# A change to a kernel

A Trainium2 kernel in raw Bass. Each change is traced through the code before it is run; then its result is given, and at the end why.

## The inputs

From the reference program:

~~~python
D_MODEL = 1024
BATCH = 1
SEQ = 1024
DEPTH = 1
CONV_DIM = D_MODEL
CONV_KERNEL = 31
POOL_DIM = D_MODEL
POOL_WINDOWS = (2, 4, 8, 16)
N_POOL_GROUPS = len(POOL_WINDOWS)
POOL_GROUP_DIM = POOL_DIM // N_POOL_GROUPS
POOL_OUT_GROUP_DIM = D_MODEL // N_POOL_GROUPS
D_FF = 2816
FFN_KERNEL = 3
IN_COLS = 2 * CONV_DIM + POOL_DIM + 2 * D_MODEL
EPS = 1e-6
kernel_name = "hybrid_gated_conformer_pool_block"
_drawn_inputs = setup_inputs
def setup_inputs(seed: int = 0) -> dict:
    key = jax.random.key(seed)
    ks = jax.random.split(key, 20)
    f32 = jnp.float32
    nrm = lambda k, shape: jax.random.normal(k, shape, f32)
    L, D = DEPTH, D_MODEL
    return {
        "x": nrm(ks[0], (BATCH, SEQ, D)),
        "w_in": nrm(ks[1], (L, D, IN_COLS)) * D ** -0.5,
        "b_in": nrm(ks[2], (L, IN_COLS)) * 0.02,
        "conv_dw_w": nrm(ks[3], (L, CONV_KERNEL, CONV_DIM)) * CONV_KERNEL ** -0.5,
        "conv_dw_b": nrm(ks[4], (L, CONV_DIM)) * 0.02,
        "conv_ln_g": 1.0 + 0.05 * nrm(ks[5], (L, CONV_DIM)),
        "conv_ln_b": 0.02 * nrm(ks[6], (L, CONV_DIM)),
        "conv_w_out": nrm(ks[7], (L, CONV_DIM, D)) * CONV_DIM ** -0.5,
        "pool_w": nrm(ks[8], (L, N_POOL_GROUPS, POOL_GROUP_DIM, POOL_OUT_GROUP_DIM)) * POOL_GROUP_DIM ** -0.5,
        "pool_scale": 1.0 + 0.05 * nrm(ks[9], (L, D)),
        "mix_w_out": nrm(ks[10], (L, D, D)) * D ** -0.5,
        "norm_mix": 1.0 + 0.05 * nrm(ks[11], (L, D)),
        "ffn_w_up": nrm(ks[12], (L, D, 2 * D_FF)) * D ** -0.5,
        "ffn_dw_w": nrm(ks[13], (L, FFN_KERNEL, 2 * D_FF)) * FFN_KERNEL ** -0.5,
        "ffn_dw_b": nrm(ks[14], (L, 2 * D_FF)) * 0.02,
        "ffn_w_down": nrm(ks[15], (L, D_FF, D)) * D_FF ** -0.5,
        "norm_ffn": 1.0 + 0.05 * nrm(ks[16], (L, D)),
        "norm_final": 1.0 + 0.05 * nrm(ks[17], (D,)),
    }
def setup_inputs(seed=0):
    import zlib
    import numpy as np
    out = dict(_drawn_inputs(seed))
    spreads = {}
    factors = {'b_in': 6.445,
     'conv_dw_b': 4.413,
     'conv_ln_g': 2.858,
     'conv_ln_b': 8.0,
     'ffn_dw_b': 4.066,
     'pool_scale': 3.492,
     'norm_ffn': 2.711}
    for name, (base, spread) in spreads.items():
        noise = np.random.default_rng([zlib.crc32(name.encode()), seed]).standard_normal(out[name].shape)
        drawn = base * np.exp(spread * noise) if base else spread * noise
        out[name] = __import__('jax').numpy.asarray(drawn.astype(out[name].dtype))
    for name, factor in factors.items():
        out[name] = (out[name] * factor).astype(out[name].dtype)
    return out
~~~

## The kernel

This version passes the check below. Parts that the changes do not touch are left out, as marked.

~~~python
EPS = 1e-6
P = 128
SEQ = 1024
HALF = SEQ // 2
DM = 1024
KT = DM // P
TAPS = 31
PAD = TAPS - 1
WINDOWS = (2, 4, 8, 16)
NG = len(WINDOWS)
WPAD = max(WINDOWS)
D_FF = 2816
FT = D_FF // P
CH = 8 * P
CHUNK_PAIRS = 2
# ... lines 16 to 23 stand in the diff
NPAR = _n
START = tuple((x[0], int(x[1])) for x in (
# ... lines 26 to 30 left out
CHUNK, TURN = {}, {}
# ... lines 32 to 35 left out
        TURN[_kind, _i] = sum(2 if k == "m" else 1 for k, _ in TURN)
N_PAIRS, T_PAIRS = CHUNK["a", PAIR0] - 2 * PAIR0, TURN["a", PAIR0] - 2 * PAIR0
N_OUT = 5 * KT
N_MIX = N_OUT + KT
N_FFN = N_MIX + KT
UPC = 2 * CHUNK_PAIRS
DNC = 2
# ... lines 43 to 49 stand in the diff
    import concourse.bass as bass
    from concourse import mybir
    from contextlib import ExitStack
    f32, f32r = mybir.dt.float32, mybir.dt.float32r
# ... lines 54 to 59 stand in the diff
            return ctx.enter_context(nc.sbuf_tensor(name, [P, cols], dt))
        def two_views(name_f32, name_f32r, cols):
# ... lines 62 to 64 left out
        def sem(name):
            return ctx.enter_context(nc.semaphore(name))
        def sems(*names):
            return [sem(n) for n in names]
        TS = KT * SEQ
        h_hi, h_lo = sb("h_hi", TS, f32r), sb("h_lo", TS, f32r)
        res = sb("res", TS)
        cv, cv_r = two_views("cv", "cv_r", TS)
        ga, ga_r = two_views("ga", "ga_r", TS)
        raw = sb("raw", 2 * CH)
        w_hi, w_lo = sb("w_hi", 2 * CH, f32r), sb("w_lo", 2 * CH, f32r)
# ... lines 76 to 84 stand in the diff
        def bank(n, a=0, b=HALF):
            return ps[:, n * HALF + a:n * HALF + b]
        def tile(t, i, a=0, b=SEQ):
            return t[:, bass.ds(i * SEQ + a, b - a)]
        def span(h):
            return h * HALF, (h + 1) * HALF
        def par1(name, i):
            return par[:, bass.ds(i + _cols[name], 1)]
        csum = tmp[:, 2 * GLW:2 * GLW + SEQ]
        sgb = tmp[:, 2 * GLW + SEQ:2 * GLW + 2 * SEQ]
# ... lines 95 to 110 stand in the diff
        pw_raw = res[:, 4 * SEQ:6 * SEQ]
        pp_hi = [ga_r[:, i * SEQ:(i + 1) * SEQ] for i in range(2)]
        pp_lo = [ga_r[:, (2 + i) * SEQ:(3 + i) * SEQ] for i in range(2)]
# ... lines 114 to 141 stand in the diff
                eng.wait_ge(s, v)
        def out_of(turn):
            return 2 * turn + 2
        @block.sync
        def _(sp):
            x_s, x_d = res[:, :].rearrange("p (k n) -> p k n", k=KT), xT.rearrange("(k p) n -> p k n", p=P)
            for h in range(2):
                for q in range(2):
# ... lines 150 to 158 stand in the diff
                    sp.dma_start(raw[:, s * CH:(s + 1) * CH],
                                 wstream[bass.ds((2 * i + s) * P, P), :]).then_inc(raw_loaded[s], 16)
            o_d = outT.rearrange("(k p) n -> p k n", p=P)
# ... lines 162 to 178 stand in the diff
                pool.sem_inc(split_go, 1)
                r, hi, lo = (t[:, s * CH:(s + 1) * CH] for t in (raw, w_hi, w_lo))
                pool.tensor_scalar(hi, r, 1.0, 0.0, ALU.mult, ALU.add).then_inc(w_hi_done, 1)
                pool.wait_ge(w_hi_done, n + 1)
                pool.tensor_tensor(lo, r, hi.bitcast(f32), ALU.subtract).then_inc(w_split, 1)
            def beside(what, i):
# ... lines 185 to 202 left out
                if what == "w":
# ... lines 204 to 206 left out
                    pool.tensor_scalar(pw_hi[i % 2], r, 1.0, 0.0, ALU.mult, ALU.add).then_inc(pw_hi_done, 1)
                    pool.wait_ge(pw_hi_done, i + 1)
                    pool.tensor_tensor(pw_lo[i % 2], r, pw_hi[i % 2].bitcast(f32), ALU.subtract).then_inc(pw_lo_done, 1)
# ... lines 210 to 263 stand in the diff
                    act.wait_ge(*((s1_half, turn + 1) if h == 0 else (second, second_val)))
                    hold(turn)
# ... lines 266 to 275 left out
                read_out(turn, w_used, n + 1, tile(cv, c), ACT.Sigmoid, bias=par1("b_in", KT + c))
            def gate_a(c, turn, n):
                read_out(turn, w_used, n + 1, tile(ga, c), ACT.Sigmoid, bias=par1("b_in", 3 * KT + c))
            def gate_b(c, turn, n):
                wait(act, gb_done, c)
                if isinstance(c, int) and c == 0:
                    act.wait_ge(p_mean, 2 * NG)
                read_out(turn, w_used, n + 1, sgb, ACT.Sigmoid, bias=par1("b_in", 4 * KT + c))
# ... lines 284 to 293 left out
                    read_out(turn + m, pool_mm, 2 * g + m + 1, tile(res, 2 * g + m), ACT.Copy, scale=par1("scale", 2 * g + m))
# ... lines 295 to 305 left out
            def gate_pair(c):
                gate_a(c, 2 * c + T_PAIRS, 2 * c + N_PAIRS)
                gate_b(c, 2 * c + T_PAIRS + 1, 2 * c + N_PAIRS + 1)
            with act.Fori(PAIR0, MEAN_AT) as c:
                gate_pair(c)
            def ln_squares(c0, c1):
                for c in range(c0, c1):
                    act.wait_ge(ln["d"], c + 1)
                    wait(act, ln["sum"], c - 1)
                    act.activation(sq[c % 2], tile(cv, c), ACT.Square).then_inc(ln["sq"], 1)
            ln_squares(0, 4)
# ... lines 317 to 333 stand in the diff
            with act.Fori(0, KT // 2) as i:
                for j in range(2):
                    act.wait_ge(co_m, 2 * i + j + 1)
                    act.activation(tile(cv_r, 2 * i + j), tile(res, 2 * i + j), ACT.Copy).then_inc(co_hi, 1)
# ... lines 338 to 351 stand in the diff
                    act.activation(tile(h_hi, k, *span(h)), nt[k % 4], ACT.Copy).then_inc(n2[h]["hi"], 1)
            def up(p, s, gs, n, dn_need):
# ... lines 354 to 360 left out
                act.activation(acc_b[s], slot(2 * s + 1), ACT.Identity, bias=par1("ffn_b", p + FT), scale=par1("ffn_w", (p + FT) * 3 + 2)).then_inc(f_accb, 1)
                act.wait_ge(f_g, p + 1)
# ... lines 363 to 369 stand in the diff
                n = N_FFN + UPC + 12 * i
# ... lines 371 to 375 left out
            with act.Fori(1, STEPS // 2) as i:
# ... lines 377 to 432 stand in the diff
            for t in px + pst:
                dve.memset(t[:, 0:WPAD], 0.0).then_inc(pads, 1)
            dve.wait_ge(pads, 7)
            def conv(c, between=(), at=None):
                base = c * (TAPS - 1)
# ... lines 438 to 445 left out
                        dve.tensor_scalar(acc, glu(c, t), w, par1("conv_b", c), ALU.mult, ALU.add).then_inc(conv_tap, 1)
# ... lines 447 to 460 left out
            def pool_mean(g):
                w = WINDOWS[g]
                for j in range(2):
                    dve.wait_ge(s1_out, out_of(TURN["p", 2 * g + j]))
                    src, d, n = px[j], 1, 0
                    while d < w:
                        added(dve.tensor_tensor(pst[n][:, WPAD:], src[:, WPAD:], src[:, WPAD - d:WPAD - d + SEQ], ALU.add))
                        src, d, n = pst[n], 2 * d, 1 - n
# ... lines 469 to 475 left out
            for c in range(2, 5):
                pool_mean(c - 1)
# ... lines 478 to 487 stand in the diff
                if k == 0:
                    dve.tensor_copy(csum, sq[0]).then_inc(summed, 1)
                else:
                    dve.tensor_tensor(csum, csum, sq[k % 2], ALU.add).then_inc(summed, 1)
            for c in range(KT):
                centre(c)
# ... lines 494 to 504 stand in the diff
                    dve.tensor_tensor(tile(h_lo, c, *span(h)), tile(cv, c, *span(h)), tile(h_hi, c, *span(h)).bitcast(f32),
                                      ALU.subtract).then_inc(z_lo, 1)
            dve.wait_ge(s1_out, out_of(TURN["a", KT - 1]))
            dve.wait_ge(gb_done, KT)
            with dve.Fori(0, KT // 2) as i:
                for j in range(2):
# ... lines 511 to 513 left out
                    dve.wait_ge(co_a, m + 1)
                    dve.tensor_tensor(tile(res, m), tile(ga, m), tile(res, m), ALU.add).then_inc(co_m, 1)
# ... lines 516 to 535 stand in the diff
                    dve.wait_ge(started, p + 1)
                    for d, s_done in ((1, first_tap), (2, done)):
# ... lines 538 to 546 left out
            def down(q, n):
                for m in range(KT):
                    if m % 4 == 3:
                        dve.wait_ge(w_used, n + m // 4 + 1)
                    else:
# ... lines 552 to 558 stand in the diff
                n = N_FFN + UPC + 12 * i
# ... lines 560 to 569 left out
            def last_add(h, m):
                dve.wait_ge(x2_mm, h * KT + m + 1)
                t = tile(res, m, *span(h))
# ... lines 573 to 597 stand in the diff
            def three(out, a_hi, a_lo, b_hi, b_lo, start, stop):
# ... lines 599 to 601 left out
            def half_tile(s, out, h, mov_hi, mov_lo, ready=None):
                for k in range(KT):
                    if ready:
                        pe.wait_ge(*ready(h, k))
                    c = s * CH + k * P
# ... lines 607 to 643 stand in the diff
                    wait(pe, s1_out, 2 * turn + h - 1)
                    last = half_tile(s, slot(1, *span(h)), h, h_hi, h_lo)
# ... lines 646 to 668 left out
            def gate_pairs(c0, c1):
                with pe.Fori(c0, c1) as c:
# ... lines 671 to 708 stand in the diff
                    if dn is not None:
                        pe.wait_ge(dn_ev, dn + 2 * s + j)
                    project(n + j, j, 2 * s + j, h_hi, h_lo)
            def down(q, n, gs):
                pe.wait_ge(f_lo, 2 * q + 2)
                for m in range(KT):
# ... lines 715 to 720 left out
                    for h in range(2):
                        last = down_half(slot(m % 4, *span(h)), m, h, gs)
                    last.then_inc(w_used if m % 4 == 3 else dn_mm, 1)
            def down_half(out, m, h, gs):
                for k in range(2):
                    c = (m // 4) * CH + ((m % 4) * 2 + k) * P
                    last = three(out, w_hi[:, c:c + P], w_lo[:, c:c + P],
# ... lines 728 to 734 stand in the diff
                for s in range(2):
                    up(4 * i + 2 + s, s, n + 2 * s, None if isinstance(i, int) else 16 * i - 3)
# ... lines 737 to 742 left out
                ffn(i)
# ... lines 744 to 759 stand in the diff
                    if m % 4 == 0:
                        pe.wait_ge(w_split, n + m // 4 + 1)
# ... lines 762 to 772 stand in the diff
        k, n = w.shape
# ... lines 774 to 786 left out
    def per_channel(v):
        return v.reshape(-1, P).T
    edge = np.zeros((NG, WPAD), np.float32)
# ... lines 790 to 799 stand in the diff
    pw = np.ascontiguousarray(pool_w[0].reshape(NG, 2, P, 2, P).transpose(2, 0, 1, 3, 4).reshape(P, 2 * CH))
# ... lines 801 to 814 left out
~~~

## The check

Each version is built for the chip and then run in the instruction-level simulator with its race detector on. The run must end, and the outputs must be finite and agree with the reference within bounds. A version can fail by a data race, a semaphore race, a deadlock, NaN or inf, wrong values, a read of memory that it has not written, or a refusal by the build. The simulator fills memory that was never written with NaN and refuses most reads of bytes that still belong to an earlier tile.

## Change 1, to the kernel above

~~~diff
--- before.py
+++ after.py
@@ -16,8 +16,8 @@
 STEPS = FT // CHUNK_PAIRS
 _cols = {}
 _n = 0
-for _name, _w in (("b_in", 5 * KT), ("conv_w", KT * TAPS), ("conv_b", KT), ("ln_g", KT), ("ln_b", KT),
-                  ("scale", KT), ("norm_mix", KT), ("norm_ffn", KT), ("norm_final", KT),
+for _name, _w in (("norm_mix", KT), ("b_in", 5 * KT), ("conv_w", KT * TAPS), ("conv_b", KT), ("ln_g", KT),
+                  ("ln_b", KT), ("scale", KT), ("norm_ffn", KT), ("norm_final", KT),
                   ("ffn_w", 2 * FT * 3), ("ffn_b", 2 * FT), ("edge", NG * WPAD)):
     _cols[_name] = _n
     _n += _w
@@ -43,7 +43,7 @@
 NCHUNKS = N_FFN + STEPS * (UPC + DNC)
 BESIDE = {2: ["glu0"], 4: ["w0", "w1"], 5: ["glu1"], 8: ["lo0", "cs0"], 9: ["glu2"], 12: ["lo1", "cs1", "w2"],
           13: ["glu3"], 16: ["lo2", "cs2", "w3"], 17: ["glu4"], 20: ["cs3"], 21: ["lo3"], 22: ["glu5", "gb0"],
-          23: ["gb1"], 25: ["glu6", "cs4"], 28: ["cs5"], 29: ["glu7"], 32: ["cs6"], 35: ["cs7"]}
+          23: ["gb1"], 25: ["glu6", "cs4"], 28: ["cs5"], 29: ["glu7"], 32: ["cs6"]}
 for _c in range(PAIR0, KT):
     BESIDE.setdefault(N_PAIRS + 2 * _c + 3, []).append(f"gb{_c}")
 def build(nc, xT, wstream, pool_w, params, outT):
@@ -54,6 +54,7 @@
     ACT = mybir.ActivationFunctionType
     ALU = mybir.AluOpType
     MEAN_AT = 5
+    LAST_SQUARES = 2
     ctx = ExitStack()
     with ctx:
         def sb(name, cols, dt=f32):
@@ -76,9 +77,8 @@
         GLW = PAD + SEQ + 2
         tmp = sb("tmp", 2 * GLW + 2 * SEQ + WPAD)
         par = sb("par", NPAR)
-        ones = sb("ones", P)
-        ident = sb("ident", P)
-        small = sb("small", 64)
+        eps = sb("eps", 1)
+        mean_w = sb("mean_w", P)
         ps = ctx.enter_context(nc.psum_tensor("ps", [P, 4 * SEQ], f32))
         def slot(n, a=0, b=SEQ):
             return ps[:, n * SEQ + a:n * SEQ + b]
@@ -95,16 +95,16 @@
         def glu(c, a, n=SEQ):
             return tmp[:, bass.ds((c % 2) * GLW + a, n)]
         sq = [tmp[:, i * GLW:i * GLW + SEQ] for i in range(2)]
-        diag = tmp[:, 0:SEQ]
         acc_a = [tmp[:, i * SEQ:(i + 1) * SEQ] for i in range(2)]
         acc_b = [tmp[:, (2 + i) * SEQ:(3 + i) * SEQ] for i in range(2)]
-        nt = [tmp[:, 2 * GLW + i * HALF:2 * GLW + (i + 1) * HALF] for i in range(4)]
-        n1_sq = [tmp[:, i * HALF:(i + 1) * HALF] for i in range(KT)]
+        n2_rinv = [tmp[:, h * GLW + HALF:h * GLW + SEQ] for h in range(2)]
+        nt = [tmp[:, 2 * GLW + i * HALF:2 * GLW + (i + 1) * HALF] for i in (0, 2, 3, 1)]
+        n1_sq = [[t[:, i * HALF:(i + 1) * HALF] for i in range(KT)] for t in (tmp, cv)]
         n1_nt = [cv[:, (8 + i) * HALF:(9 + i) * HALF] for i in range(4)]
-        n1_diag = cv[:, 12 * HALF:13 * HALF]
+        n1_rinv = [cv[:, (12 + h) * HALF:(13 + h) * HALF] for h in range(2)]
         nf_sq = [tmp[:, i * HALF:(i + 1) * HALF] for i in range(2)]
         nf_sum = tmp[:, 2 * HALF:3 * HALF]
-        nf_diag = tmp[:, 3 * HALF:4 * HALF]
+        nf_rinv = [tmp[:, (3 + h) * HALF:(4 + h) * HALF] for h in range(2)]
         XW = WPAD + SEQ
         px = [cv[:, 6 * SEQ:6 * SEQ + XW], ga[:, 6 * SEQ:6 * SEQ + XW]]
         pst = [tmp[:, 2 * GLW + SEQ:2 * GLW + SEQ + XW], res[:, 6 * SEQ:6 * SEQ + XW]]
@@ -114,28 +114,28 @@
         GW = 4 * P
         pw_hi = [ga_r[:, (4 + i) * SEQ:(4 + i) * SEQ + GW] for i in range(2)]
         pw_lo = [ga_r[:, (4 + i) * SEQ + GW:(4 + i) * SEQ + 2 * GW] for i in range(2)]
-        par_loaded, pw_loaded, out_stored = sems("par_loaded", "pw_loaded", "out_stored")
+        gain_loaded, par_loaded, pw_loaded, out_stored = sems("gain_loaded", "par_loaded", "pw_loaded", "out_stored")
         xre_loaded = sem("xre_loaded")
         x_loaded = [[sem(f"x_loaded{h}{q}") for q in range(2)] for h in range(2)]
         raw_loaded = [sem(f"raw_loaded{s}") for s in range(2)]
         split_go, w_hi_done, w_split, w_used = sems("split_go", "w_hi_done", "w_split", "w_used")
         consts, act_go = sems("consts", "act_go")
         s1_half, s1_out, pool_mm = sems("s1_half", "s1_out", "pool_mm")
-        n1 = [{n: sem(f"n1_{h}_{n}") for n in ("sq_a", "sq_v", "sum", "ss", "std", "rinv", "diag", "bc", "val", "hi", "lo")} for h in range(2)]
+        n1 = [{n: sem(f"n1_{h}_{n}") for n in ("sq_a", "sq_v", "sum", "var", "std", "rinv", "val", "hi", "lo_v", "lo_p")} for h in range(2)]
         pads, sums, pw_hi_done, pw_lo_done, p_mean, p_hi, p_lo = sems(
             "pads", "sums", "pw_hi_done", "pw_lo_done", "p_mean", "p_hi", "p_lo")
         val_out, glu_done, conv_tap, conv_last, cv_done, cs_done, gb_done = sems(
             "val_out", "glu_done", "conv_tap", "conv_last", "cv_done", "cs_done", "gb_done")
-        ln = {n: sem("ln_" + n) for n in ("mean", "d", "sq", "sum", "ss", "std", "rinv", "diag", "bc", "n", "z")}
+        ln = {n: sem("ln_" + n) for n in ("mean", "d", "sq", "sum", "var", "std", "rinv", "n", "z")}
         z_hi, z_lo = sems("z_hi", "z_lo")
         co_a, co_m, co_hi, co_lo = sems("co_a", "co_m", "co_hi", "co_lo")
-        x1_done = sem("x1_done")
+        x1_done, mix_half = sems("x1_done", "mix_half")
         n2_sq, n2_sum = sems("n2_sq", "n2_sum")
-        n2 = [{n: sem(f"n2_{h}_{n}") for n in ("ss", "std", "rinv", "diag", "bc", "val", "hi", "lo")} for h in range(2)]
+        n2 = [{n: sem(f"n2_{h}_{n}") for n in ("var", "std", "rinv", "val", "hi", "lo_v", "lo_p")} for h in range(2)]
         f_acca, f_accb, f_ca1, f_ca, f_cb1, f_cb, f_gelu, f_g, f_hi, f_lo, dn_mm, dn_ev = sems(
             "f_acca", "f_accb", "f_ca1", "f_ca", "f_cb1", "f_cb", "f_gelu", "f_g", "f_hi", "f_lo", "dn_mm", "dn_ev")
-        x2_mm, x2_done = sems("x2_mm", "x2_done")
-        nf = [{n: sem(f"nf_{h}_{n}") for n in ("zero", "sq", "sum", "ss", "std", "rinv", "diag", "bc", "out")} for h in range(2)]
+        x2_mm, x2_done, last_gain, last_out = sems("x2_mm", "x2_done", "last_gain", "last_out")
+        nf = [{n: sem(f"nf_{h}_{n}") for n in ("sq", "sum", "var", "std", "rinv", "out")} for h in range(2)]
         block = ctx.enter_context(nc.Block())
         def wait(eng, s, v):
             if not (isinstance(v, int) and v <= 0):
@@ -150,9 +150,10 @@
                     k, (a, b) = slice(4 * q, 4 * q + 4), span(h)
                     sp.dma_start(x_s[:, k, a:b], x_d[:, k, a:b]).then_inc(x_loaded[h][q], 16)
                 if h == 0:
-                    sp.dma_start(par[:, :], params).then_inc(par_loaded, 16)
+                    sp.dma_start(par[:, 0:KT], params[:, 0:KT]).then_inc(gain_loaded, 16)
                     for s in range(2):
                         sp.dma_start(raw[:, s * CH:(s + 1) * CH], wstream[s * P:(s + 1) * P, :]).then_inc(raw_loaded[s], 16)
+            sp.dma_start(par[:, KT:], params[:, KT:]).then_inc(par_loaded, 16)
             with sp.Fori(1, NCHUNKS // 2) as i:
                 for s in range(2):
                     sp.wait_ge(w_split, 2 * i + s - 1)
@@ -162,17 +163,16 @@
             for h in range(2):
                 for q in range(4):
                     k, (a, b) = slice(2 * q, 2 * q + 2), span(h)
-                    sp.wait_ge(nf[h]["out"], 2 * (q + 1))
+                    if h and q == 3:
+                        sp.wait_ge(last_out, 2)
+                    else:
+                        sp.wait_ge(nf[h]["out"], 2 * (q + 1))
                     sp.dma_start(o_d[:, k, a:b], x_s[:, k, a:b]).then_inc(out_stored, 16)
             sp.wait_ge(out_stored, 128)
         @block.gpsimd
         def _(pool):
-            pool.memset(ones[:, :], 1.0).then_inc(consts, 1)
-            pool.memset(small[:, 60:61], EPS).then_inc(consts, 1)
-            pool.memset(ident[:, :], 0.0).then_inc(consts, 1)
-            pool.wait_ge(consts, 3)
-            pool.affine_select(out=ident[:, :], in_=ident[:, :], compare_op=ALU.not_equal, fill=1.0,
-                               base=0, pattern=[[-1, P]], channel_multiplier=1).then_inc(consts, 1)
+            pool.memset(mean_w[:, :], 1.0 / DM).then_inc(consts, 1)
+            pool.memset(eps[:, :], EPS).then_inc(consts, 1)
             def split(n, s, i):
                 pool.wait_ge(raw_loaded[s], 16 * (i + 1))
                 wait(pool, w_used, n - 1)
@@ -210,54 +210,74 @@
             LOOSE = max(BESIDE) // 2 + 1
             for n in range(2):
                 split(n, n, 0)
-            for k in range(1, KT):
-                pool.wait_ge(n1[1]["sq_a"], k + 1)
+            def low_halves(z, h, bufs):
+                for k in range(1, KT, 2):
+                    pool.wait_ge(z["hi"], k + 1)
+                    pool.tensor_tensor(tile(h_lo, k, *span(h)), bufs[k % 4], tile(h_hi, k, *span(h)).bitcast(f32),
+                                       ALU.subtract).then_inc(z["lo_p"], 1)
+            pool.wait_ge(n1[1]["sq_a"], 1)
+            for k in range(1, KT - LAST_SQUARES):
                 if k > 1:
                     pool.wait_ge(n1[1]["sum"], k - 1)
-                pool.tensor_tensor(n1_sq[0], n1_sq[0], n1_sq[k], ALU.add).then_inc(n1[1]["sum"], 1)
+                pool.wait_ge(n1[1]["sq_a"], k + 1)
+                pool.tensor_tensor(n1_sq[1][0], n1_sq[1][0], n1_sq[1][k], ALU.add).then_inc(n1[1]["sum"], 1)
+            low_halves(n1[1], 1, n1_nt)
             for n in range(2, 2 * LOOSE):
                 split(n, n % 2, n // 2)
                 for x in BESIDE.get(n, ()):
                     beside(x[:-1], int(x[-1]))
-            with pool.Fori(LOOSE, NCHUNKS // 2) as i:
-                for s in range(2):
-                    split(2 * i + s, s, i)
-            for h in range(2):
-                for m in range(KT):
+            def splits(i0, i1):
+                with pool.Fori(i0, i1) as i:
+                    for s in range(2):
+                        split(2 * i + s, s, i)
+            splits(LOOSE, N_FFN // 2 + 1)
+            for h in range(2):
+                low_halves(n2[h], h, nt)
+            splits(N_FFN // 2 + 1, NCHUNKS // 2)
+            for h in range(2):
+                n = KT - LAST_SQUARES * h
+                for m in range(1, n):
                     pool.wait_ge(nf[h]["sq"], m + 1)
-                    if m:
-                        pool.wait_ge(nf[h]["sum"], m)
-                    else:
-                        pool.wait_ge(nf[h]["zero"], 1)
-                    pool.tensor_tensor(nf_sum, nf_sum, nf_sq[m % 2], ALU.add).then_inc(nf[h]["sum"], 1)
+                    if m > 1:
+                        pool.wait_ge(nf[h]["sum"], m - 1)
+                    elif h:
+                        pool.wait_ge(nf[0]["var"], 1)
+                    pool.tensor_tensor(nf_sum, nf_sq[0] if m == 1 else nf_sum, nf_sq[m % 2], ALU.add).then_inc(nf[h]["sum"], 1)
+            pool.wait_ge(nf[1]["sq"], KT)
+            last = [tile(res, k, *span(1)) for k in range(KT - 2, KT)]
+            for j in range(2):
+                pool.tensor_scalar(last[j], last[j], par1("norm_final", KT - 2 + j), None, ALU.mult).then_inc(last_gain, 1)
+            pool.wait_ge(nf[1]["rinv"], 1)
+            for j in range(2):
+                pool.wait_ge(last_gain, j + 1)
+                pool.tensor_tensor(last[j], last[j], nf_rinv[1], ALU.mult).then_inc(last_out, 1)
         @block.scalar
         def _(act):
-            eps = small[:, 60:61]
+            def deviation(z, dst, var, halves=1):
+                act.wait_ge(z["var"], halves)
+                act.activation(dst, var, ACT.Sqrt, bias=eps[:, :]).then_inc(z["std"], 1)
             def square1(h, k):
                 act.wait_ge(x_loaded[h][k // 4], 16)
-                if h:
-                    act.wait_ge(n1[0]["ss"], 1)
-                act.activation(n1_sq[k], tile(res, k, *span(h)), ACT.Square).then_inc(n1[h]["sq_a"], 1)
-            def deviation1(h):
-                act.wait_ge(n1[h]["ss"], 1)
-                act.activation(small[:, 8 * h:8 * h + 4], bank(4 + 2 * h, 0, 4), ACT.Sqrt, bias=eps, scale=1.0 / DM).then_inc(n1[h]["std"], 1)
+                act.activation(n1_sq[h][k], tile(res, k, *span(h)), ACT.Square).then_inc(n1[h]["sq_a"], 1)
             def high1(h, k):
                 act.wait_ge(n1[h]["val"], k + 1)
                 act.activation(tile(h_hi, k, *span(h)), n1_nt[k % 4], ACT.Copy).then_inc(n1[h]["hi"], 1)
-            act.wait_ge(consts, 4)
             for k in range(0, KT, 2):
                 square1(0, k)
-            deviation1(0)
+            act.wait_ge(consts, 2)
+            deviation(n1[0], n1_rinv[0], bank(4))
             for k in range(KT):
                 high1(0, k)
                 square1(1, k)
-            deviation1(1)
+            deviation(n1[1], n1_rinv[1], bank(6))
             for k in range(KT):
                 high1(1, k)
             def hold(i):
                 if not isinstance(i, int):
                     act.sem_inc(act_go, 1)
-            act.wait_ge(n1[1]["lo"], KT)
+            act.wait_ge(n1[1]["lo_v"], KT // 2)
+            act.wait_ge(n1[1]["lo_p"], KT // 2)
+            act.wait_ge(par_loaded, 16)
             act.dma_start(pw_raw, pool_w).then_inc(pw_loaded, 16)
             def read_out(turn, second, second_val, out_ap, func, **kw):
                 for h in range(2):
@@ -317,17 +337,26 @@
             gate_a(MEAN_AT, 2 * MEAN_AT + T_PAIRS, 2 * MEAN_AT + N_PAIRS)
             ln_squares(4, KT)
             gate_b(MEAN_AT, 2 * MEAN_AT + T_PAIRS + 1, 2 * MEAN_AT + N_PAIRS + 1)
-            act.wait_ge(ln["ss"], 1)
-            act.activation(small[:, 16:16 + KT], slot(3, 0, KT), ACT.Sqrt, bias=eps, scale=1.0 / DM).then_inc(ln["std"], 1)
-            gate_pair(MEAN_AT + 1)
+            deviation(ln, csum, slot(3), 2)
+            def ln_silu(c0, c1):
+                for c in range(c0, c1):
+                    act.wait_ge(ln["n"], c + 1)
+                    act.activation(tile(cv, c), tile(cv, c), ACT.Silu, bias=par1("ln_b", c), scale=par1("ln_g", c)).then_inc(ln["z"], 1)
+            gate_a(MEAN_AT + 1, 2 * (MEAN_AT + 1) + T_PAIRS, 2 * (MEAN_AT + 1) + N_PAIRS)
+            ln_silu(0, 3)
+            gate_b(MEAN_AT + 1, 2 * (MEAN_AT + 1) + T_PAIRS + 1, 2 * (MEAN_AT + 1) + N_PAIRS + 1)
+            ln_silu(3, 6)
             gate_a(KT - 1, 2 * (KT - 1) + T_PAIRS, 2 * (KT - 1) + N_PAIRS)
-            for c in range(KT):
-                act.wait_ge(ln["n"], c + 1)
-                act.activation(tile(cv, c), tile(cv, c), ACT.Silu, bias=par1("ln_b", c), scale=par1("ln_g", c)).then_inc(ln["z"], 1)
-            gate_b(KT - 1, 2 * (KT - 1) + T_PAIRS + 1, 2 * (KT - 1) + N_PAIRS + 1)
-            for h in range(2):
+            ln_silu(6, KT)
+            act.wait_ge(gb_done, KT - 1)
+            turn = TURN["b", KT - 1]
+            for h in range(2):
+                act.wait_ge(*((s1_half, turn + 1) if h == 0 else (w_used, N_OUT)))
+                act.activation(sgb[:, h * HALF:(h + 1) * HALF], slot(1, *span(h)), ACT.Sigmoid,
+                               bias=par1("b_in", 5 * KT - 1)).then_inc(s1_out, 1)
                 for c in range(KT):
-                    act.wait_ge(ln["z"], c + 1)
+                    if h == 0:
+                        act.wait_ge(ln["z"], c + 1)
                     act.activation(tile(h_hi, c, *span(h)), tile(cv, c, *span(h)), ACT.Copy).then_inc(z_hi, 1)
             act.wait_ge(z_lo, 2 * KT)
             xr = xT.rearrange("(k p) n -> p k n", p=P)
@@ -338,14 +367,17 @@
                 act.wait_ge(co_lo, 2 * i + 2)
                 act.dma_start(res[:, bass.ds(2 * i * SEQ, 2 * SEQ)].rearrange("p (k n) -> p k n", k=2),
                               xr[:, bass.ds(2 * i, 2), :]).then_inc(xre_loaded, 16)
-            for k in range(KT):
+            for k in range(KT - 1):
                 act.wait_ge(x1_done, k + 1)
                 wait(act, n2_sum, k - 1)
                 act.activation(sq[k % 2], tile(res, k), ACT.Square).then_inc(n2_sq, 1)
-            for h in range(2):
-                z = n2[h]
-                act.wait_ge(z["ss"], 1)
-                act.activation(small[:, 32 + 8 * h:36 + 8 * h], slot(3, h * HALF, h * HALF + 4), ACT.Sqrt, bias=eps, scale=1.0 / DM).then_inc(z["std"], 1)
+            act.wait_ge(n2_sum, KT - 2)
+            for h in range(2):
+                act.wait_ge(x1_done, KT + h)
+                act.activation(sq[(KT - 1) % 2][:, h * HALF:(h + 1) * HALF], tile(res, KT - 1, *span(h)),
+                               ACT.Square).then_inc(n2_sq, 1)
+            for h in range(2):
+                deviation(n2[h], n2_rinv[h], slot(2, *span(h)))
             for h in range(2):
                 for k in range(KT):
                     act.wait_ge(n2[h]["val"], k + 1)
@@ -363,7 +395,8 @@
                 if dn_need is not None:
                     act.wait_ge(w_used, dn_need)
                 act.activation(tile(cv_r, gs), acc_b[s], ACT.Copy).then_inc(f_hi, 1)
-            act.wait_ge(n2[1]["lo"], KT)
+            act.wait_ge(n2[1]["lo_v"], KT // 2)
+            act.wait_ge(n2[1]["lo_p"], KT // 2)
             up(0, 0, 0, N_FFN, None)
             up(1, 1, 1, N_FFN + 2, None)
             def ffn(i):
@@ -377,56 +410,56 @@
                 ffn(i)
             for h in range(2):
                 z = nf[h]
-                act.wait_ge(z["zero"], 1)
                 for m in range(KT):
                     act.wait_ge(x2_done, h * KT + m + 1)
                     if m >= 2:
-                        act.wait_ge(z["sum"], m - 1)
+                        act.wait_ge(z["sum"], max(m - 2, 1))
+                    elif h:
+                        act.wait_ge(nf[0]["sum"], KT - 1)
                     act.activation(nf_sq[m % 2], tile(res, m, *span(h)), ACT.Square).then_inc(z["sq"], 1)
-                act.wait_ge(z["ss"], 1)
-                act.activation(small[:, 16 + 8 * h:20 + 8 * h], bank(6, 0, 4), ACT.Sqrt, bias=eps, scale=1.0 / DM).then_inc(z["std"], 1)
+                    if h and m == 2:
+                        deviation(nf[0], nf_rinv[0], bank(6))
+            deviation(nf[1], nf_rinv[1], bank(7))
         @block.vector
         def _(dve):
-            def invert(z, std, n, dst, fresh=None):
+            def invert(z, dst):
                 dve.wait_ge(z["std"], 1)
-                dve.reciprocal(small[:, std + n:std + 2 * n], small[:, std:std + n]).then_inc(z["rinv"], 1)
+                dve.reciprocal(dst, dst).then_inc(z["rinv"], 1)
+            def normed(z, h, gain, rinv, bufs, fourth=None):
                 dve.wait_ge(z["rinv"], 1)
-                if fresh:
-                    dve.wait_ge(*fresh)
-                for j in range(n):
-                    dve.tensor_scalar(dst[:, j * P:(j + 1) * P], ident[:, :], small[:, std + n + j:std + n + j + 1], None,
-                                      ALU.mult).then_inc(z["diag"], 1)
-            def normed(z, h, gain, src_bc, bufs, base):
+                shared = z is not n1[0]
+                lows = [0]
                 def low(k):
-                    dve.wait_ge(z["hi"], base + k + 1)
-                    dve.tensor_tensor(tile(h_lo, k, *span(h)), bufs[k % len(bufs)], tile(h_hi, k, *span(h)).bitcast(f32),
-                                      ALU.subtract).then_inc(z["lo"], 1)
+                    if shared and k % 2:
+                        return
+                    dve.wait_ge(z["hi"], k + 1)
+                    dve.tensor_tensor(tile(h_lo, k, *span(h)), bufs[k % 4], tile(h_hi, k, *span(h)).bitcast(f32),
+                                      ALU.subtract).then_inc(z["lo_v"], 1)
+                    lows[0] += 1
                 for k in range(KT):
-                    wait(dve, z["lo"], base + k - len(bufs) + 1)
-                    dve.scalar_tensor_tensor(out=bufs[k % len(bufs)], in0=tile(res, k, *span(h)), scalar=par1(gain, k),
-                                             in1=src_bc, op0=ALU.mult, op1=ALU.mult).then_inc(z["val"], 1)
+                    if k == 3 and fourth:
+                        dve.wait_ge(*fourth)
+                    if k >= 4:
+                        if shared and k % 2:
+                            dve.wait_ge(z["lo_p"], k // 2 - 1)
+                        else:
+                            dve.wait_ge(z["lo_v"], k // 2 - 1 if shared else k - 3)
+                    dve.scalar_tensor_tensor(out=bufs[k % 4], in0=tile(res, k, *span(h)), scalar=par1(gain, k),
+                                             in1=rinv, op0=ALU.mult, op1=ALU.mult).then_inc(z["val"], 1)
                     if k:
                         low(k - 1)
                 low(KT - 1)
-            dve.wait_ge(consts, 4)
+                dve.wait_ge(z["lo_v"], lows[0])
+                if shared:
+                    dve.wait_ge(z["lo_p"], KT // 2)
             for k in range(1, KT, 2):
                 dve.wait_ge(x_loaded[0][k // 4], 16)
-                dve.tensor_tensor(n1_sq[k], tile(res, k, *span(0)), tile(res, k, *span(0)), ALU.mult).then_inc(n1[0]["sq_v"], 1)
-            for n in (4, 2, 1):
-                if n == 4:
-                    dve.wait_ge(n1[0]["sq_a"], KT // 2)
-                    dve.wait_ge(n1[0]["sq_v"], KT // 2)
-                else:
-                    dve.wait_ge(n1[0]["sum"], 3 - n)
-                dve.tensor_tensor(tmp[:, 0:n * HALF], tmp[:, 0:n * HALF], tmp[:, n * HALF:2 * n * HALF], ALU.add).then_inc(n1[0]["sum"], 1)
+                dve.tensor_tensor(n1_sq[0][k], tile(res, k, *span(0)), tile(res, k, *span(0)), ALU.mult).then_inc(n1[0]["sq_v"], 1)
+            dve.wait_ge(gain_loaded, 16)
+            for h in range(2):
+                invert(n1[h], n1_rinv[h])
+                normed(n1[h], h, "norm_mix", n1_rinv[h], n1_nt)
             dve.wait_ge(par_loaded, 16)
-            for h in range(2):
-                invert(n1[h], 8 * h, 4, n1_diag, (n1[0]["bc"], 1) if h else None)
-                dve.wait_ge(n1[h]["bc"], 1)
-                if h:
-                    dve.wait_ge(n1[0]["lo"], KT)
-                normed(n1[h], h, "norm_mix", bank(5 + 2 * h), n1_nt, 0)
-            dve.wait_ge(n1[1]["lo"], KT)
             for c in range(2):
                 dve.memset(glu(c, 0, PAD), 0.0).then_inc(pads, 1)
             dve.memset(csum, 0.0).then_inc(pads, 1)
@@ -478,10 +511,12 @@
                 conv(c)
             with dve.Fori(5, KT) as c:
                 conv(c)
-            dve.wait_ge(ln["mean"], 1)
+            dve.wait_ge(cs_done, KT - 1)
+            dve.wait_ge(cv_done, KT)
+            dve.tensor_tensor(csum, csum, tile(cv, KT - 1), ALU.add).then_inc(cs_done, 1)
+            dve.wait_ge(ln["mean"], 2)
             def centre(c):
-                dve.scalar_tensor_tensor(out=tile(cv, c), in0=slot(2), scalar=-1.0 / DM, in1=tile(cv, c),
-                                         op0=ALU.mult, op1=ALU.add).then_inc(ln["d"], 1)
+                dve.tensor_tensor(tile(cv, c), tile(cv, c), slot(2), ALU.subtract).then_inc(ln["d"], 1)
             def add_square(squared, summed, k):
                 dve.wait_ge(squared, k + 1)
                 wait(dve, summed, k)
@@ -494,11 +529,10 @@
                 if c:
                     add_square(ln["sq"], ln["sum"], c - 1)
             add_square(ln["sq"], ln["sum"], KT - 1)
-            dve.wait_ge(ln["sum"], KT)
-            invert(ln, 16, KT, diag)
-            dve.wait_ge(ln["bc"], 1)
+            invert(ln, csum)
+            dve.wait_ge(ln["rinv"], 1)
             for c in range(KT):
-                dve.tensor_tensor(tile(cv, c), slot(2), tile(cv, c), ALU.mult).then_inc(ln["n"], 1)
+                dve.tensor_tensor(tile(cv, c), tile(cv, c), csum, ALU.mult).then_inc(ln["n"], 1)
             for h in range(2):
                 for c in range(KT):
                     dve.wait_ge(z_hi, h * KT + c + 1)
@@ -516,20 +550,20 @@
                     dve.wait_ge(co_hi, m + 1)
                     dve.tensor_tensor(tile(ga_r, m), tile(res, m), tile(cv_r, m).bitcast(f32), ALU.subtract).then_inc(co_lo, 1)
             dve.wait_ge(xre_loaded, 16 * (KT // 2))
-            for m in range(KT):
+            for m in range(KT - 1):
                 dve.wait_ge(w_used, N_MIX + m + 1)
                 dve.tensor_tensor(tile(res, m), slot(m % 2), tile(res, m), ALU.add).then_inc(x1_done, 1)
                 if m:
                     add_square(n2_sq, n2_sum, m - 1)
-            add_square(n2_sq, n2_sum, KT - 1)
-            dve.wait_ge(n2_sum, KT)
-            for h in range(2):
-                invert(n2[h], 32 + 8 * h, 4, diag[:, h * HALF:(h + 1) * HALF])
-            for h in range(2):
-                dve.wait_ge(n2[h]["bc"], 1)
-                if h:
-                    dve.wait_ge(n2[0]["lo"], KT)
-                normed(n2[h], h, "norm_ffn", slot(2, *span(h)), nt, 0)
+            for h in range(2):
+                dve.wait_ge(*((mix_half, 1) if h == 0 else (w_used, N_FFN)))
+                dve.tensor_tensor(tile(res, KT - 1, *span(h)), slot((KT - 1) % 2, *span(h)), tile(res, KT - 1, *span(h)),
+                                  ALU.add).then_inc(x1_done, 1)
+                if h == 0:
+                    add_square(n2_sq, n2_sum, KT - 2)
+            for h in range(2):
+                invert(n2[h], n2_rinv[h])
+                normed(n2[h], h, "norm_ffn", n2_rinv[h], nt, (n2[1]["var"], 1))
             def up(p, s, gs):
                 for f, acc, started, first_tap, done, n in ((p, acc_a[s], f_acca, f_ca1, f_ca, 2 * s),
                                                             (p + FT, acc_b[s], f_accb, f_cb1, f_cb, 2 * s + 1)):
@@ -552,7 +586,6 @@
                         dve.wait_ge(dn_mm, 6 * q + m - m // 4 + 1)
                     wait(dve, dn_ev, 8 * q + m)
                     dve.tensor_tensor(tile(res, m), slot(m % 4), tile(res, m), ALU.add).then_inc(dn_ev, 1)
-            dve.wait_ge(n2[1]["lo"], KT)
             for s in range(2):
                 up(s, s, s)
             def ffn(i):
@@ -573,25 +606,22 @@
                 dve.tensor_tensor(t, bank((h * KT + m) % 6), t, ALU.add).then_inc(x2_done, 1)
             def final(h, k):
                 if k == 0:
-                    dve.wait_ge(nf[h]["bc"], 1)
+                    dve.wait_ge(nf[h]["rinv"], 1)
                 t = tile(res, k, *span(h))
-                dve.scalar_tensor_tensor(out=t, in0=t, scalar=par1("norm_final", k), in1=bank(7),
+                dve.scalar_tensor_tensor(out=t, in0=t, scalar=par1("norm_final", k), in1=nf_rinv[h],
                                          op0=ALU.mult, op1=ALU.mult).then_inc(nf[h]["out"], 1)
-            dve.memset(nf_sum, 0.0).then_inc(nf[0]["zero"], 1)
             for m in range(KT):
                 last_add(0, m)
             for m in range(3):
                 last_add(1, m)
-            invert(nf[0], 16, 4, nf_diag)
-            dve.wait_ge(nf[0]["ss"], 1)
-            dve.memset(nf_sum, 0.0).then_inc(nf[1]["zero"], 1)
+            invert(nf[0], nf_rinv[0])
             for m in range(3, KT):
                 last_add(1, m)
                 final(0, m - 3)
             for k in range(KT - 3, KT):
                 final(0, k)
-            invert(nf[1], 24, 4, nf_diag, (nf[0]["bc"], 1))
-            for k in range(KT):
+            invert(nf[1], nf_rinv[1])
+            for k in range(KT - 2):
                 final(1, k)
         @block.tensor
         def _(pe):
@@ -607,37 +637,43 @@
                     last = three(out, w_hi[:, c:c + P], w_lo[:, c:c + P],
                                  tile(mov_hi, k, *span(h)), tile(mov_lo, k, *span(h)), k == 0, k == KT - 1)
                 return last
-            def project(n, s, dst, mov_hi, mov_lo, ready=None):
+            def project(n, s, dst, mov_hi, mov_lo, ready=None, half_sem=None):
                 pe.wait_ge(w_split, n + 1)
                 for h in range(2):
                     last = half_tile(s, slot(dst, *span(h)), h, mov_hi, mov_lo, ready)
-                last.then_inc(w_used, 1)
-            def pair_half(n, dst, h, ready, half_sem=None):
-                if h == 0:
-                    pe.wait_ge(w_split, n + 2)
+                    if h or half_sem:
+                        last.then_inc(w_used if h else half_sem, 1)
+            def pair_half(n, dst, h, ready, half_sem=None, between=(), at=None):
                 for k in range(KT):
-                    pe.wait_ge(ready, k + 1)
+                    if k == at:
+                        between()
+                    pe.wait_ge(*ready(k))
                     for j in range(2):
+                        if h == 0 and k == 0:
+                            pe.wait_ge(w_split, n + j + 1)
                         c = ((n + j) % 2) * CH + k * P
                         last = three(slot(dst + j, *span(h)), w_hi[:, c:c + P], w_lo[:, c:c + P],
                                      tile(h_hi, k, *span(h)), tile(h_lo, k, *span(h)), k == 0, k == KT - 1)
                         if k == KT - 1 and (h or (j and half_sem)):
                             last.then_inc(w_used if h else half_sem, 1)
-            def sum_positions(dst, src, n, done):
-                for j in range(n):
-                    last = nc.tensor.matmul(dst[:, j:j + 1], src[:, j * P:(j + 1) * P], ones[:, 0:1],
-                                            start=True, stop=True)
+            def mean_of(dst, srcs, done):
+                for i, (waits, src) in enumerate(srcs):
+                    for w in waits:
+                        pe.wait_ge(*w)
+                    last = nc.tensor.matmul(dst, mean_w[:, :], src, start=i == 0, stop=i == len(srcs) - 1)
                 last.then_inc(done, 1)
-            pe.wait_ge(consts, 4)
-            def broadcast1(h):
-                z = n1[h]
-                pe.wait_ge(z["sum"], 3 if h == 0 else KT - 1)
-                sum_positions(bank(4 + 2 * h), n1_sq[0], 4, z["ss"])
-                pe.wait_ge(z["diag"], 4)
-                nc.tensor.matmul(bank(5 + 2 * h), ones[:, :], n1_diag, start=True, stop=True).then_inc(z["bc"], 1)
-            for h in range(2):
-                broadcast1(h)
-                pair_half(0, 0, h, n1[h]["lo"], s1_half)
+            def low_of(z, shared):
+                if not shared:
+                    return lambda k: (z["lo_v"], k + 1)
+                return lambda k: (z["lo_p"] if k % 2 else z["lo_v"], k // 2 + 1)
+            pe.wait_ge(consts, 2)
+            mean_of(bank(4), [([(n1[0]["sq_v" if k % 2 else "sq_a"], k // 2 + 1)], n1_sq[0][k]) for k in range(KT)], n1[0]["var"])
+            def variance1():
+                first, rest = KT - LAST_SQUARES - 1, range(KT - LAST_SQUARES, KT)
+                mean_of(bank(6), [([(n1[1]["sq_a"], k + 1)], n1_sq[1][k]) for k in rest]
+                        + [([(n1[1]["sum"], first)], n1_sq[1][0])], n1[1]["var"])
+            pair_half(0, 0, 0, low_of(n1[0], False), s1_half, variance1, KT - 1)
+            pair_half(0, 0, 1, low_of(n1[1], True), s1_half)
             def through_slot1(kind_n, s, turn):
                 pe.wait_ge(w_split, kind_n + 1)
                 for h in range(2):
@@ -671,38 +707,34 @@
                     for j in range(2):
                         through_slot1(2 * c + N_PAIRS + j, j, 2 * c + T_PAIRS + j)
             gate_pairs(PAIR0, MEAN_AT)
-            pe.wait_ge(cs_done, KT)
-            for h in range(2):
-                last = nc.tensor.matmul(slot(2, *span(h)), ones[:, :], csum[:, h * HALF:(h + 1) * HALF], start=True, stop=True)
-            last.then_inc(ln["mean"], 1)
+            for h in range(2):
+                mean_of(slot(2, *span(h)), [([(cs_done, KT)], csum[:, h * HALF:(h + 1) * HALF])], ln["mean"])
             gate_pairs(MEAN_AT, MEAN_AT + 1)
-            pe.wait_ge(ln["sum"], KT)
-            sum_positions(slot(3, 0, KT), csum, KT, ln["ss"])
-            gate_pairs(MEAN_AT + 1, MEAN_AT + 2)
-            pe.wait_ge(ln["diag"], KT)
-            for h in range(2):
-                last = nc.tensor.matmul(slot(2, *span(h)), ones[:, :], diag[:, h * HALF:(h + 1) * HALF], start=True, stop=True)
-            last.then_inc(ln["bc"], 1)
-            gate_pairs(MEAN_AT + 2, KT)
-            def pairs(first_n, read_out, mov_hi, mov_lo, ready):
+            for h in range(2):
+                mean_of(slot(3, *span(h)), [([(ln["sum"], KT)], csum[:, h * HALF:(h + 1) * HALF])], ln["var"])
+            gate_pairs(MEAN_AT + 1, KT)
+            def pairs(first_n, free, read_out, mov_hi, mov_lo, ready, last_half=None):
                 def two(i):
                     for j in range(2):
-                        wait(pe, read_out, 2 * i + j - 1)
-                        project(first_n + 2 * i + j, j, j, mov_hi, mov_lo, ready if isinstance(i, int) and j == 0 else None)
+                        if isinstance(i, int) and i == 0:
+                            pe.wait_ge(*free[j])
+                        else:
+                            pe.wait_ge(read_out, 2 * i + j - 1)
+                        project(first_n + 2 * i + j, j, j, mov_hi, mov_lo,
+                                ready if isinstance(i, int) and i == 0 and j == 0 else None,
+                                last_half if isinstance(i, int) and i and j else None)
                 two(0)
-                with pe.Fori(1, KT // 2) as i:
+                n = KT // 2 - (last_half is not None)
+                with pe.Fori(1, n) as i:
                     two(i)
-            pe.wait_ge(val_out, KT)
-            pe.wait_ge(s1_out, out_of(TURN["b", KT - 1]))
-            pairs(N_OUT, co_a, h_hi, h_lo, lambda h, k: (z_lo, h * KT + k + 1))
-            pe.wait_ge(co_a, KT)
-            pairs(N_MIX, x1_done, cv_r, ga_r, lambda h, k: (co_lo, k + 1))
-            pe.wait_ge(n2_sum, KT)
-            for h in range(2):
-                sum_positions(slot(3, h * HALF, h * HALF + 4), csum[:, h * HALF:(h + 1) * HALF], 4, n2[h]["ss"])
-            for h in range(2):
-                pe.wait_ge(n2[h]["diag"], 4)
-                nc.tensor.matmul(slot(2, *span(h)), ones[:, :], diag[:, h * HALF:(h + 1) * HALF], start=True, stop=True).then_inc(n2[h]["bc"], 1)
+                if last_half is not None:
+                    two(KT // 2 - 1)
+            pairs(N_OUT, ((val_out, KT), (s1_out, out_of(TURN["b", KT - 1]))), co_a, h_hi, h_lo, lambda h, k: (z_lo, h * KT + k + 1))
+            pairs(N_MIX, ((co_a, KT - 1), (co_a, KT)), x1_done, cv_r, ga_r, lambda h, k: (co_lo, k + 1), mix_half)
+            for h in range(2):
+                a, b = span(h)
+                mean_of(slot(2, a, b), [([(n2_sum, KT - 1)], csum[:, a:b]), ([(n2_sq, KT + h)], sq[(KT - 1) % 2][:, a:b])],
+                        n2[h]["var"])
             def up(p, s, n, dn):
                 wait(pe, f_cb, p - 1)
                 for j in range(2):
@@ -728,7 +760,7 @@
                                  tile(cv_r, gs + k, *span(h)), tile(ga_r, gs + k, *span(h)), k == 0, k == 1)
                 return last
             for h in range(2):
-                pair_half(N_FFN, 0, h, n2[h]["lo"])
+                pair_half(N_FFN, 0, h, low_of(n2[h], True))
             up(1, 1, N_FFN + 2, None)
             def ffn(i):
                 n = N_FFN + UPC + 12 * i
@@ -744,16 +776,11 @@
             q, n = STEPS - 1, NCHUNKS - 2
             pe.wait_ge(f_lo, 2 * q + 2)
             pe.wait_ge(dn_ev, 8 * q)
-            def statistics(h):
+            def variance(h):
                 z = nf[h]
-                pe.wait_ge(z["sum"], KT)
-                sum_positions(bank(6), nf_sum, 4, z["ss"])
-            def broadcast(h):
-                z = nf[h]
-                pe.wait_ge(z["diag"], 4)
-                if h:
-                    pe.wait_ge(nf[0]["out"], KT)
-                nc.tensor.matmul(bank(7), ones[:, :], nf_diag, start=True, stop=True).then_inc(z["bc"], 1)
+                n = KT - LAST_SQUARES * h
+                mean_of(bank(6 + h), [([(z["sum"], n - 1)], nf_sum)] + [([(z["sq"], m + 1)], nf_sq[m % 2]) for m in range(n, KT)],
+                        z["var"])
             for h in range(2):
                 for m in range(KT):
                     t = h * KT + m
@@ -762,11 +789,8 @@
                     wait(pe, x2_done, t - 5)
                     down_half(bank(t % 6), m, h, 0).then_inc(x2_mm, 1)
                     if h and m == 2:
-                        statistics(0)
-                    if h and m == 4:
-                        broadcast(0)
-            statistics(1)
-            broadcast(1)
+                        variance(0)
+            variance(1)
 def lay_out(np, x, w_in, b_in, conv_dw_w, conv_dw_b, conv_ln_g, conv_ln_b, conv_w_out, pool_w, pool_scale,
             mix_w_out, norm_mix, ffn_w_up, ffn_dw_w, ffn_dw_b, ffn_w_down, norm_ffn, norm_final):
     def block_tiles(w):
@@ -790,10 +814,10 @@
     for g, w in enumerate(WINDOWS):
         edge[g] = w / np.minimum(np.arange(1, WPAD + 1), w)
     params = np.ascontiguousarray(np.concatenate([
-        per_channel(b_in[0]),
+        per_channel(norm_mix[0]), per_channel(b_in[0]),
         conv_dw_w[0].reshape(TAPS, KT, P).transpose(2, 1, 0).reshape(P, KT * TAPS),
         per_channel(conv_dw_b[0]), per_channel(conv_ln_g[0]), per_channel(conv_ln_b[0]), per_channel(pool_scale[0]),
-        per_channel(norm_mix[0]), per_channel(norm_ffn[0]), per_channel(norm_final),
+        per_channel(norm_ffn[0]), per_channel(norm_final),
         ffn_dw_w[0].reshape(3, 2 * FT, P).transpose(2, 1, 0).reshape(P, 2 * FT * 3),
         per_channel(ffn_dw_b[0]), np.broadcast_to(edge.reshape(1, -1), (P, NG * WPAD)),
     ], axis=1))
~~~

### Trace

1. Hunks in order.
 - Column table and `lay_out`: `norm_mix` moves to column 0; `BESIDE` loses `cs7`.
 - `ones`, `ident`, `small` go; `eps`, `mean_w` come. `n1_sq` doubles (tmp, cv); `n1_rinv`, `n2_rinv`, `nf_rinv` replace the diag tiles; `nt` is permuted.
 - Semaphores: `gain_loaded`, `mix_half`, `last_gain`, `last_out`, `var`, `lo_v`, `lo_p` are new.
 - sync: `par` loaded in two DMAs; last store waits `last_out`.
 - gpsimd: odd low halves, partial sums, last two output tiles.
 - scalar: `deviation` over full width, layer-norm and last gate interleaved, last n2 square in halves.
 - vector: `invert` in place, shared `normed`, last `csum` add.
 - tensor: `mean_of` by accumulated matmuls, `variance1` inside `pair_half`, `pairs` with per-slot waits.

2. Parameters. `_cols` and the `concatenate` both run norm_mix, b_in, conv_w, conv_b, ln_g, ln_b, scale, norm_ffn, norm_final, ffn_w, ffn_b, edge. `par[:, 0:KT]` is exactly norm_mix, and vector waits `gain_loaded` before `normed`. Scalar and vector both wait `par_loaded` before other columns. Pool's norm_final read follows `nf[1]["sq"]`, which comes after both. Closed.

3. First norm, half 0. Scalar writes even tiles, vector odd ones; PE waits `k // 2 + 1` on the matching semaphore, so k=7 waits `sq_v` 4 of 4. Pool increments `consts` twice, and scalar and PE wait for 2. Sqrt reads bank 4 into cv at 12*HALF; n1_sq[1] takes 0..7, n1_nt 8..11, rinv 12..13 of 16 halves. Disjoint. tmp needs 4096 columns and has 2112+2048+16 = 4176.

4. First norm, half 1: can `variance1` block PE? It sits before k=7 of half 0 and waits `sq_a` 8, sum 5. Scalar's square1(1,7) follows high1(0,7), which needs val 8; vector's k=7 waits `lo_v` 4. No step depends on PE's k=7. Pool sums k=1..5, five increments, and PE adds tiles 6 and 7: all eight counted once. Its group is in bank 6 while banks 0 and 2 stay open; the Trainium skill's PSUM page scopes `first_mm` clearing to the bank holding the output, so the open sums survive.

5. `normed`, shared. Even lows on vector, odd on pool. k=4 waits `lo_v` 1 (low 0), k=5 `lo_p` 1 (low 1), k=6 `lo_v` 2, k=7 `lo_p` 2. Each low waits `hi`, so scalar's read has ended too. Final waits are 4 and 4. In the unshared case k=7 waits `lo_v` 4, covering low 3. PE asks the same counters by parity. The half-1 lows on pool precede split 2, which needs `w_used` 1 from that very projection: no cycle.
 Later owners of cv and `res` (scalar's DMA into `pw_raw`, gates) wait both low counters, hence every square, val and hi.

6. Column sum. Pool supplies cs0..cs6; vector waits `cs_done` 7 and `cv_done` 8, then increments to 8. Two engines increment, but the eighth is ordered behind the seventh. The body of `cs` is left out, but the wait covers its seven increments. PE's mean increments `ln["mean"]` twice and vector waits 2 before overwriting `csum`. mean_w already holds 1/1024, and centre subtracts plainly.

7. Layer-norm variance. Slot 3, both banks, from `csum` after sum 8; scalar waits `var` 2, then overwrites `csum`. Both matmul reads have ended. Reciprocal waits `std`, multiply waits `rinv`. Is any other engine in banks 6 and 7? PE goes on into slot 1. Closed.

8. Scalar's new order. gate_b(6) follows silu 0..2, which need only vector's multiplies, and those wait nothing from gate 6. If b7 is chunk 39, N_PAIRS is 24, gb5 sits at 37 and waits `w_used` 36, met by b5. For b7, scalar waits `gb_done` 7, then `s1_half` turn+1, then writes `h_hi` half 0. Could PE still be reading that? Half 0 of b7 is the last reader of span 0, and the PE page states matmuls complete in program order. Half 1 waits `w_used` N_OUT = 40. The body that increments `s1_half` is left out; `read_out` uses the same wait to read the finished half.

9. `pairs`. Chunk 40 needs `val_out` 8 for slot 0; chunk 41 needs `s1_out` of b7 for slot 1. For N_MIX, slot 0 was last held by output tile 6, read at `co_a` 7; slot 1 by tile 7, at 8. With `last_half`, n is 3: trips 0, 1, 2 and then an integer 3, whose j=1 increments `mix_half` after half 0. Vector reads bank 2 while PE writes bank 3: different banks.

10. Second norm. x1_done runs 7, then 8, 9; scalar waits 8 and 9. It waits `n2_sum` 6 before refilling sq[1], whose tile 5 is the sixth sum. The seventh sum takes tile 6; PE adds csum and sq[1] per half with `n2_sq` 8 and 9. Does a Sqrt output hit a live buffer? n2_rinv[0] is sq[0]'s upper half, last read by sum 7; n2_rinv[1] is sq[1]'s upper half, read by the `var[1]` matmul that scalar waits for. nt[3] is csum's upper half, and vector's k=3 waits `n2[1]["var"]`; nt[0] is csum's lower half, finished with `var[0]`. All held.

11. Pool placement there. N_FFN = 56, so splits run through n=57 (wait `w_used` 56, all mixing chunks), then the lows, then n=58. PE's first FFN pair needs `w_split` 57 and 58, then lows; split 58 needs `w_used` 57 after them. No deadlock. Scalar's acc_a write waits both low counters.

12. Final norm. h=0: sums m=1..7, seven; variance(0) waits 7. Scalar at m=2 waits 1, m=3 waits 1, m=4 waits 2, m=7 waits 5: tile m-2 is then consumed. h=1 starts after sum 7, pool's m=1 after `nf[0]["var"]`. Five sums plus sq 7 and 8 on PE cover eight tiles. Scalar's deviation(nf[0]) sits after h=1 m=2, which needs x2_done 11 and sum 1; vector has issued three adds of half 1 before its invert, giving 11, and pool's sum needs variance(0), which PE issues after t=10. No cycle.

13. Pool's last tiles. After `sq` 8 scalar has read them; gain multiply, `last_gain` wait, then nf_rinv[1] after `rinv`. Vector finals cover k=0..5, so `out` reaches 6 and sync's waits 2, 4, 6 and `last_out` 2 are met. The operands are SBUF, legal for GpSimd. The `None` second scalar with one op was accepted on vector; the Trainium skill does not say otherwise for pool.

14. Weighing: no fault found. The riskiest new accesses are n2_rinv and nt over live csum and sq, held by `dve.wait_ge(*fourth)` and the `z["var"]` wait in `deviation`. What remains is left-out lines and pool's pointer-scalar `tensor_scalar`. The forecast is a pass.

Verdict before the run: it passes the check (chance of passing: 85 in 100).

### Result

The version passed the check.

## Why change 1 passed

A near version failed with a data race:

~~~text
RaceCondition: Single-core race (core 0)
WRITE(tmp) without proper synchronization with prior op READ(tmp) which is PE instruction #2802, but this WRITE is only synchronized with PE instructions through #2801.
Prior Instruction I-5611 :  PE Matmult wait:S[n2_sum]>=7 out=[dt.float32@ps_set+2560:[[4096, 128], [1, 512]]] in=[dt.float32@tmp_set+2624:[[4176, 128], [1, 512]], dt.float32@mean_w_set:[[128, 128], [1, 128]]] start_tensor_calc=True stop_tensor_calc=False tile_size=(128, 128) tile_position=(0, 0) 
[cut]
~~~

From that version to this one:

~~~diff
--- before.py
+++ after.py
@@ -99,5 +99,5 @@
         acc_b = [tmp[:, (2 + i) * SEQ:(3 + i) * SEQ] for i in range(2)]
         n2_rinv = [tmp[:, h * GLW + HALF:h * GLW + SEQ] for h in range(2)]
-        nt = [tmp[:, 2 * GLW + i * HALF:2 * GLW + (i + 1) * HALF] for i in range(4)]
+        nt = [tmp[:, 2 * GLW + i * HALF:2 * GLW + (i + 1) * HALF] for i in (0, 2, 3, 1)]
         n1_sq = [[t[:, i * HALF:(i + 1) * HALF] for i in range(KT)] for t in (tmp, cv)]
         n1_nt = [cv[:, (8 + i) * HALF:(9 + i) * HALF] for i in range(4)]
@@ -414,5 +414,5 @@
                     act.wait_ge(x2_done, h * KT + m + 1)
                     if m >= 2:
-                        act.wait_ge(z["sum"], m - 1)
+                        act.wait_ge(z["sum"], max(m - 2, 1))
                     elif h:
                         act.wait_ge(nf[0]["sum"], KT - 1)
@@ -426,5 +426,5 @@
                 dve.wait_ge(z["std"], 1)
                 dve.reciprocal(dst, dst).then_inc(z["rinv"], 1)
-            def normed(z, h, gain, rinv, bufs):
+            def normed(z, h, gain, rinv, bufs, fourth=None):
                 dve.wait_ge(z["rinv"], 1)
                 shared = z is not n1[0]
@@ -438,4 +438,6 @@
                     lows[0] += 1
                 for k in range(KT):
+                    if k == 3 and fourth:
+                        dve.wait_ge(*fourth)
                     if k >= 4:
                         if shared and k % 2:
@@ -562,5 +564,5 @@
             for h in range(2):
                 invert(n2[h], n2_rinv[h])
-                normed(n2[h], h, "norm_ffn", n2_rinv[h], nt)
+                normed(n2[h], h, "norm_ffn", n2_rinv[h], nt, (n2[1]["var"], 1))
             def up(p, s, gs):
                 for f, acc, started, first_tap, done, n in ((p, acc_a[s], f_acca, f_ca1, f_ca, 2 * s),
~~~

The tightest place is the second norm. `mean_of` reads `csum` in two halves on PE, while vector's `normed` for half 0 refills `nt`, which overlays `csum`.

GLW is 1056, so `csum` starts at 2112 and its upper half at 2624. The message's read is `tmp_set+2624` with `wait:S[n2_sum]>=7`, output at 2560, which is bank 5: the half-1 variance matmul #2802.

In the near version `nt` was `for i in range(4)`, so that half was `nt[1]`, written at k=1. Before it vector had only `n2[0]`'s `std`, which rests on `n2[0]["var"]`; that covers PE through #2801. The cut message does not name the writer; it is likely the k=1 `scalar_tensor_tensor`.

Here the order `(0, 2, 3, 1)` makes that half `nt[3]`, first written at k=3, and `dve.wait_ge(*fourth)` waits there for `(n2[1]["var"], 1)`. That increment hangs on the last half-1 matmul, after #2802, and the TensorE page has matmuls complete in program order. `nt[0]`, the lower half, is free once `n2[0]["var"]` is set.

The rule, from the message, is that a write must be properly synchronized with the other engine's prior read of those bytes.

The trace in hindsight. Step 10 decided it: it put `nt[3]` on `csum`'s upper half and quoted the `n2[1]["var"]` wait, the very read the near run names (2112 + 512 = 2624).

Recounted and standing: 4176 columns, N_FFN 56, `lo_v` and `lo_p` 4 each, final sums seven and five.

Step 6 rested on the left-out `cs` body and step 8 on the left-out increment of `s1_half`. Step 13 guessed that pool accepts `tensor_scalar` with `None`. The pass settles all three for build and simulator; a chip was not run.

To carry over. When scratch tiles are laid over a buffer that another engine reads in halves, check for each half that the first overwrite is ordered after that half's own read, not only after an earlier half's.
